# A change to a kernel

A Trainium2 kernel in Tile. Each change is traced through the code before it is run; then its result is given, and at the end why.

## The inputs

From the reference program:

~~~python
D_MODEL = 1024
BATCH = 1
SEQ = 1024
DEPTH = 1
DEC_BATCH = 8
DEC_SEQ = 1
PAST_LEN = 8192
PAGE_SIZE = 128
D_A = D_MODEL
CHUNK = 128
GW_A = 128
G_A = D_A // GW_A
D_B = D_MODEL
H_B = 16
BW_B = D_B // H_B
CONV_W = 4
C_RG = 8.0
EPS = 1e-6
SPLIT_SIZES = (D_A, D_A, D_A, D_B, D_B, D_MODEL, D_MODEL)
SPLIT_IDX = tuple(int(s) for s in np.cumsum(SPLIT_SIZES)[:-1])
D_IN = int(sum(SPLIT_SIZES))
kernel_name = "hybrid_gmlp_rglru_decoder_step"
_drawn_inputs = setup_inputs
def setup_inputs(seed: int = 0) -> dict:
    key = jax.random.key(seed)
    ks = jax.random.split(key, 24)
    f32 = jnp.float32
    n = lambda k, shape, s: jax.random.normal(k, shape, f32) * s
    a0 = jax.random.uniform(ks[19], (DEPTH, D_B), f32, 0.9, 0.999)
    p = a0 ** (1.0 / C_RG)
    lam = jnp.log(p) - jnp.log1p(-p)
    return {
        "x_prompt": n(ks[0], (BATCH, SEQ, D_MODEL), 1.0),
        "x_sample": n(ks[1], (DEC_BATCH, DEC_SEQ, D_MODEL), 1.0),
        "c_prompt": n(ks[2], (BATCH, D_MODEL), 1.0),
        "c_sample": n(ks[3], (DEC_BATCH, D_MODEL), 1.0),
        "state_rglru_h": n(ks[4], (DEPTH, DEC_BATCH, D_B), 0.5),
        "state_conv": n(ks[5], (DEPTH, DEC_BATCH, CONV_W - 1, D_B), 1.0),
        "w_ada": n(ks[6], (DEPTH, D_MODEL, 3 * D_MODEL), 0.5 * D_MODEL ** -0.5),
        "b_ada": n(ks[7], (DEPTH, 3 * D_MODEL), 0.01),
        "norm_g": 1.0 + n(ks[8], (DEPTH, D_MODEL), 0.05),
        "w_in": n(ks[9], (DEPTH, D_MODEL, D_IN), D_MODEL ** -0.5),
        "v_norm_g": 1.0 + n(ks[10], (DEPTH, D_A), 0.05),
        "w_s": n(ks[11], (DEPTH, G_A, CHUNK, CHUNK), CHUNK ** -0.5),
        "b_s": 1.0 + n(ks[12], (DEPTH, G_A, CHUNK), 0.1),
        "conv_w": n(ks[13], (DEPTH, CONV_W, D_B), CONV_W ** -0.5),
        "conv_b": n(ks[14], (DEPTH, D_B), 0.01),
        "w_rg_a": n(ks[15], (DEPTH, H_B, BW_B, BW_B), BW_B ** -0.5),
        "b_rg_a": n(ks[16], (DEPTH, D_B), 0.01),
        "w_rg_x": n(ks[17], (DEPTH, H_B, BW_B, BW_B), BW_B ** -0.5),
        "b_rg_x": n(ks[18], (DEPTH, D_B), 0.01),
        "lam": lam,
        "w_pa": n(ks[20], (DEPTH, D_A, D_MODEL), D_A ** -0.5),
        "w_pb": n(ks[21], (DEPTH, D_B, D_MODEL), D_B ** -0.5),
        "w_out": n(ks[22], (DEPTH, D_MODEL, D_MODEL), D_MODEL ** -0.5),
        "final_g": 1.0 + n(ks[23], (D_MODEL,), 0.05),
    }
def setup_inputs(seed=0):
    import zlib
    import numpy as np
    out = dict(_drawn_inputs(seed))
    spreads = {}
    factors = {'b_s': 4.782, 'b_rg_a': 31.678, 'b_rg_x': 8.0}
    for name, (base, spread) in spreads.items():
        noise = np.random.default_rng([zlib.crc32(name.encode()), seed]).standard_normal(out[name].shape)
        drawn = base * np.exp(spread * noise) if base else spread * noise
        out[name] = __import__('jax').numpy.asarray(drawn.astype(out[name].dtype))
    for name, factor in factors.items():
        out[name] = (out[name] * factor).astype(out[name].dtype)
    return out
~~~

## The kernel

This version passes the check below. Parts that the changes do not touch are left out, as marked.

~~~python
from contextlib import ExitStack
import concourse.bass as bass
import concourse.tile as tile
from concourse import mybir
from concourse.masks import make_identity
from concourse._compat import with_exitstack
F32 = mybir.dt.float32
F32R = mybir.dt.float32r
AF = mybir.ActivationFunctionType
ALU = mybir.AluOpType
P = 128
D = 1024
KT = D // P
NP = 1024
NS = 8
T = NP + NS
NT = NP // P
CH = T // 3
QW = T // 4
QP = NP // 4
HT = T // 2
HD = 512
NF = 2
EPS = 1e-6
EVAC_PRIO = 400
C_RG = 8.0
NSLOT = 36
O_U, O_V, O_GA, O_XB, O_GB, O_ZA, O_ZB = (i * D for i in range(7))
V_SH, V_SC, V_NG, V_CB, V_BE, V_BO, V_LAM, V_CW, V_END = 0, 8, 16, 24, 32, 40, 48, 56, 88
class InOrder:
    def __init__(self, tc, eng, on):
        self.tc, self.eng, self.on = tc, eng, on
    def __getattr__(self, name):
        f = getattr(self.eng, name)
        def call(*args, **kwargs):
            ins = f(*args, **kwargs)
            if self.on[0]:
                self.last = self.tc.keep_in_program_order(ins).ins
            return ins
        return call
# ... lines 41 to 75 left out
):
    nc = tc.nc
    in_order = [False]
    V, A, TE = (InOrder(tc, e, in_order) for e in (nc.vector, nc.scalar, nc.tensor))
    G, S = (InOrder(tc, e, in_order) for e in (nc.gpsimd, nc.sync))
    const = ctx.enter_context(tc.tile_pool(name="const", bufs=1))
    slots = ctx.enter_context(tc.tile_pool(name="slots", bufs=NSLOT))
    sml = ctx.enter_context(tc.tile_pool(name="sml", bufs=2))
    psp = [None]
    drm = ctx.enter_context(tc.tile_pool(name="drm", bufs=1, space=bass.MemoryType.DRAM))
    win = w_in[0]
    wada = w_ada[0]
    def ctile(shape, name, dt=F32):
        return const.tile(shape, dt, tag=name, name=name)
    def slot(name, shape=None, dt=F32):
        t = slots.tile([P, T], dt, tag="s", name=name)
# ... lines 92 to 102 left out
    def bank(name):
        if pairs_of_banks[0]:
            return pair_bank(name)[:, 0, :]
        return psp[0].tile([P, HD], F32, tag="ps", name=name)
    def pair_bank(name):
        return psp[0].tile([P, 2, HD], F32, tag="pp", name=name)
# ... lines 109 to 111 left out
    aux, wst = [None], [None]
    def new_phase(bufs=8):
        phase.close()
        pairs_of_banks[0] = bufs == 4
        psp[0] = phase.enter_context(
            tc.tile_pool(
                name="psp", bufs=bufs, space=bass.MemoryType.PSUM, reuse_waits="tile"
            )
        )
        for pool, name in ((wst, "wst"), (aux, "aux")):
            pool[0] = phase.enter_context(tc.tile_pool(name=name, bufs=4, reuse_waits="tile"))
    new_phase()
    def half_tile(name):
        return aux[0].tile([P, HT], F32, tag="fk", name=name, bufs=5 if pairs_of_banks[0] else 3)
    def tok8(tt):
        return tt // 2 * QW + tt % 2 * P
    def tok(tt):
        return (tt % 4) // 2 * QW + tt % 2 * P
    def split(hi, lo, src):
        A.activation(hi, src, AF.Copy)
        V.tensor_tensor(lo, src, hi.bitcast(F32), ALU.subtract)
    last_w = [None]
    def load_raw(name, shape, parts):
        raw = wst[0].tile(shape, F32, tag="raw", name=f"raw_{name}", bufs=4)
        for dst, src in parts(raw):
            last_w[0] = S.dma_start(out=dst, in_=src).ins
        return raw
    def load_split(name, shape, parts):
        raw = load_raw(name, shape, parts)
        hi = wst[0].tile(shape, F32R, tag="wf", name=f"hi_{name}", bufs=4)
        lo = wst[0].tile(shape, F32R, tag="wf", name=f"lo_{name}", bufs=4)
        split(hi[:], lo[:], raw[:])
        return hi, lo
    def load_w(name, w2d, col):
        return load_split(
            name,
            [P, KT, P],
            lambda r: [(r[:], w2d[:, col : col + P].rearrange("(k p) n -> p k n", p=P))],
        )
# ... lines 151 to 169 left out
    def warm(n):
        for _ in range(n):
            TE.matmul(wup[:, 0:P], ident, ident, start=True, stop=True)
    pre_act = ctile([P, 2], "pre_act")
    A.activation(pre_act, nhalf, AF.Silu)
    def inv_rms(name, ss, rows, n):
        ms = sml.tile([P, 8], F32, tag="ms", name=f"ms_{name}", bufs=4)
        rs = sml.tile([P, 8], F32, tag="rs", name=f"rs_{name}", bufs=4)
        V.tensor_scalar(ms[:rows, :n], ss, 1.0 / D, EPS, ALU.mult, ALU.add)
        G.tensor_tensor(
            rs[:rows, :n], ms[:rows, :n], nhalf[:rows, 0:1].broadcast_to([rows, n]), ALU.pow
        )
        return rs[:rows, :n]
    crow = sml.tile([72, P], F32, tag="rows", name="crow", bufs=5)
    nc.sync.dma_start(out=crow[0:64, :], in_=c_sample.rearrange("b (k p) -> (b k) p", p=P))
    nc.sync.dma_start(out=crow[64:72, :], in_=c_prompt.rearrange("b (k p) -> (b k) p", p=P))
    def ada_parts(kt, half):
        rows = wada[half * HD : (half + 1) * HD]
        return lambda r: [
            (
                r[:, :, j * P : (j + 1) * P],
                rows[:, j * D + kt * P : j * D + (kt + 1) * P].rearrange("(k p) n -> p k n", p=P),
            )
            for j in range(2)
        ]
    def ada_raw(kt):
        out = []
        for q in range(2):
            if kt < 8:
                raw = slot(f"raw_ada{kt}_{q}", [P, 4, 2 * P])
            else:
                raw = wst[0].tile([P, 4, 2 * P], F32, tag="raw", name=f"raw_ada{kt}_{q}", bufs=4)
            for dst, src in ada_parts(kt, q)(raw):
                last_w[0] = nc.sync.dma_start(out=dst, in_=src).ins
            out.append(raw)
        return out
    adas = {}
    def ada_hi(kt, q):
        hi = wst[0].tile([P, 4, 2 * P], F32R, tag="wf", name=f"hi_ada{kt}_{q}", bufs=4)
        A.activation(hi[:], adar[kt][q][:], AF.Copy)
        adas[kt, q] = [hi]
    def ada_lo(kt, q):
        lo = wst[0].tile([P, 4, 2 * P], F32R, tag="wf", name=f"lo_ada{kt}_{q}", bufs=4)
        V.tensor_tensor(lo[:], adar[kt][q][:], adas[kt, q][0][:].bitcast(F32), ALU.subtract)
        adas[kt, q].append(lo)
    def ada_split(kt, q):
        ada_hi(kt, q)
        ada_lo(kt, q)
# ... lines 218 to 230 left out
    def x_src(tt):
        return x_prompt[0, tt * P : (tt + 1) * P, :] if tt < NT else x_sample[:, 0, :]
    xts = {}
    def x_load(tt):
        if tt in (6, 7):
            xt = aux[0].tile([P, D], F32, tag="x", name=f"x{tt}", bufs=2)
        else:
            xt = slot(f"x{tt}", [P, D])[0 : P if tt < NT else NS]
        xts[tt] = xt
        if tt in (6, 7):
            with tc.issue_after(last_w[0]):
                last_w[0] = nc.sync.dma_start(out=xt, in_=x_src(tt)).ins
        else:
            last_w[0] = nc.sync.dma_start(out=xt, in_=x_src(tt)).ins
    xrs = {}
    def x_sq(tt):
        rows = P if tt < NT else NS
        ss = xrs[tt] = sml.tile([P, 1], F32, tag="ssx", name=f"ssx{tt}", bufs=4)[:rows]
        A.activation(junk[:rows], xts[tt], AF.Square, accum_out=ss)
    def x_ms(tt):
        xrs[tt] = inv_rms(f"x{tt}", xrs[tt], P if tt < NT else NS, 1)
    def x_rms(tt):
        x_sq(tt)
        x_ms(tt)
    def x_scale(tt, eng):
        eng.tensor_scalar(xts[tt], xts[tt], xrs[tt], None, ALU.mult)
    vec = ctile([P, V_END], "vec")
    def vec_load(eng, parts):
        a = parts[0][0]
        e = parts[-1][0] + parts[-1][1].shape[0] // P
        vrow = sml.tile([e - a, P], F32, tag="rows", name=f"vrow{a}", bufs=5)
# ... lines 262 to 282 left out
    def vec_fin(vrow, a, e):
        ps = bank(f"vec{a}")
        TE.transpose(ps[:, 0 : e - a], vrow, ident[0 : e - a, 0 : e - a])
        A.activation(vec[:, a:e], ps[:, 0 : e - a], AF.Copy)
# ... lines 287 to 290 left out
    def wv_raw(kt):
        raw = wvr[kt] = wst[0].tile([P, 2, HD], F32, tag="raw", name=f"raw_wv{kt}", bufs=4)
        for half in range(2):
            c0 = O_V + half * HD
            last_w[0] = nc.sync.dma_start(
                out=raw[:, half], in_=win[kt * P : (kt + 1) * P, c0 : c0 + HD]
            ).ins
# ... lines 298 to 307 left out
    def ada_mm(kt, q):
        if q == 0:
            adaps[kt] = bank(f"ada{kt}")
        ps = adaps[kt]
        for k in range(4):
            for j, w in enumerate(adas[kt, q]):
                TE.matmul(
                    ps[0:41, 0 : 2 * P],
                    scp[:, 4 * q + k, 0:41],
                    w[:, k, :],
                    start=(q == 0 and k == 0 and j == 0),
                    stop=(q == 1 and k == 3 and j == 1),
                )
    def ada_full(kt, q):
        if q == 0:
            adaps[kt] = bank(f"ada{kt}")
        for k in range(4):
            TE.matmul(
                adaps[kt][0:9, 0 : 2 * P],
                scf[:, 4 * q + k, 0:9],
                adar[kt][q][:, k, :],
                start=(q == 0 and k == 0),
                stop=(q == 1 and k == 3),
            )
    ats = {}
    def ada_at(kt):
        ps = adaps[kt]
        at = ats[kt] = sml.tile([9, 2, P], F32, tag="at", name=f"at{kt}", bufs=1)
        atv = at[:].rearrange("p j n -> p (j n)")
        if kt < NF:
            A.activation(atv, ps[0:9, 0 : 2 * P], AF.Copy)
        else:
            A.activation(atv, ps[32:41, 0 : 2 * P], AF.Copy)
            V.tensor_tensor(atv, ps[0:9, 0 : 2 * P], atv, ALU.add)
    def ada_ss(kt):
        ps, at = adaps[kt], ats[kt]
# ... lines 344 to 356 left out
    def make_ht(kt, t0, n):
        ps = bank(f"ht{kt}_{t0}")
        for j in range(n):
            TE.transpose(ps[:, j * P : (j + 1) * P], xts[t0 + j][:, kt * P : (kt + 1) * P], ident)
        return ps, kt, t0, n
    def h_tile(kt, half):
        if (kt, half) not in h:
            h[kt, half] = slots.tile([P, 2, HT], F32R, tag="s", name=f"h{kt}_{half}")
        return h[kt, half]
    def runs(t0, n):
        if n == 4 and t0 % 4 == 0:
            return [(0, n)]
        out, a = [], t0
        while a < t0 + n:
            b = min(t0 + n, a // 2 * 2 + 2)
            out.append((a - t0, b - a))
            a = b
        return out
    def put_h(ps, kt, t0, n, mid=None, *args):
        a8, s8 = av[:, kt, 8:9], sv[:, kt, 8:9]
        hf = sml.tile([P, HD], F32, tag="hf", name=f"hf{kt}_{t0}", bufs=1)[:, 0 : n * P]
# ... lines 378 to 397 left out
    def make_h(kt, t0, n):
        put_h(*make_ht(kt, t0, n))
    def make_hs():
        ps = bank("hts")
        for kt in range(KT):
            TE.transpose(
                ps[:, kt * NS : (kt + 1) * NS],
                xts[NT][:, kt * P : (kt + 1) * P],
                ident[0:NS, 0:NS],
            )
        pq = ps[:, 0 : KT * NS].rearrange("p (k b) -> p k b", k=KT)
        V.tensor_tensor(pq, pq, av[:, :, 0:8], ALU.mult)
        V.tensor_tensor(pq, pq, sv[:, :, 0:8], ALU.add)
        split(hsp[:, :, 0:8], hsp[:, :, 32:40], pq)
        for kt in range(KT):
            for half in range(2):
                hv = [
                    h[kt, half][:, j, :].rearrange("p (c x) -> p c x", c=2)[:, :, QP:QW]
                    for j in range(2)
                ]
                split(
                    hv[0],
                    hv[1],
                    pq[:, kt, 4 * half : 4 * half + 4].rearrange("p (c x) -> p c x", c=2),
                )
# ... lines 423 to 425 left out
    def wv_hi(kt, half):
        t = slot(f"wv{kt}_{half}", [P, 2, HD], F32R)
        wv[kt, half] = (t[:, 0], t[:, 1])
        return t[:, 0], wvr[kt][:, half]
    def wv_lo(kt, half):
        hi, lo = wv[kt, half]
        V.tensor_tensor(lo, wvr[kt][:, half], hi.bitcast(F32), ALU.subtract)
    def wv_split(kt, half):
        A.activation(*wv_hi(kt, half), AF.Copy)
        wv_lo(kt, half)
    def tok_mm(ps, xhl, whl, k, rows, c0, sl, passes=(0, 1, 2)):
        xh, xl = xhl
        wh, wl = whl
        for j in passes:
            a, b = ((xh, wh), (xh, wl), (xl, wh))[j]
            TE.matmul(
                ps[0:rows, 0 : sl.stop - sl.start],
                a[:, c0 : c0 + rows],
                b[:, sl],
                start=(k == 0 and j == 0),
                stop=(k == KT - 1 and j == 2),
            )
    def packed_mm(ps, pk, whl, k, sl):
        for j, b in enumerate(whl):
            TE.matmul(
                ps[0:41, 0 : sl.stop - sl.start],
                pk[:, k, 0:41],
                b[:, sl],
                start=(k == 0 and j == 0),
                stop=(k == KT - 1 and j == 1),
            )
    def unpack(dst, ps, n):
        A.activation(dst, ps[32 : 32 + n, :], AF.Copy)
        V.tensor_tensor(dst, ps[0:n, :], dst, ALU.add)
    h0s = slice(0, HD)
    vps = {}
    def v_mm(kt, tts, half):
        for tt in tts:
            if (tt, half) not in vps:
                vps[tt, half] = bank(f"v{tt}_{half}")
        for j in range(3):
            for tt in tts:
                ht = h[kt, tt // 4]
                hx = (ht[:, 0], ht[:, 1])
                tok_mm(vps[tt, half], hx, wv[kt, half], kt, P, tok(tt), h0s, (j,))
# ... lines 471 to 473 left out
    ada_full(0, 1)
    x_rms(0)
    A.activation(*wv_hi(0, 0), AF.Copy)
    ada_at(0)
    x_scale(0, V)
    warm(3)
    ada_ss(0)
# ... lines 481 to 484 left out
    wv_lo(0, 1)
    x_rms(1)
    v_mm(0, (0,), 0)
    x_scale(1, V)
    v_mm(0, (0,), 1)
    ada_full(1, 0)
# ... lines 491 to 506 left out
    x_load(3)
    x_scale(2, V)
    ada_split(2, 0)
    v_mm(1, (0, 1), 0)
# ... lines 511 to 529 left out
    v_mm(1, (2,), 1)
    ada_split(3, 1)
    for kt in range(2, KT):
        nx = kt + 1 < KT
        if kt == 2:
            v_mm(kt, (0, 1, 2), 0)
        if nx:
            ada_mm(kt + 1, 0)
            ada_mm(kt + 1, 1)
            ada_at(kt + 1)
            if kt + 2 < KT:
                ada_split(kt + 2, 0)
                ada_hi(kt + 2, 1)
# ... lines 543 to 553 left out
            if kt + 2 < KT:
                wv_raw(kt + 2)
            if kt + 3 < KT:
                adar[kt + 3] = ada_raw(kt + 3)
            if kt + 2 < 8:
                x_load(kt + 2)
        if kt < 7:
            x_rms(kt + 1)
            x_scale(kt + 1, G)
        else:
            for q in range(2):
                make_h(q, 4, 4)
        v_mm(kt, (1, 2) if kt == 2 else (0, 1, 2), 1)
    in_order[0] = False
    vl1 = vec_load(
        nc.sync,
# ... lines 570 to 579 left out
    vd = drm.tile([NP, D], F32, tag="vd", name="vd")
    def v_evac(tt, half, ps):
        st = half_tile(f"vst{tt}_{half}")[:, 0:HD]
        V.tensor_copy(st, ps)
        A.activation(junk[:, 0:HD], ps, AF.Square, accum_out=ssv[:, tt, half : half + 1])
        nc.sync.dma_start(out=vd[tt * P : (tt + 1) * P, half * HD : (half + 1) * HD], in_=st)
    vsr = slot("vsr", [P, D])[0:NS]
    def v_tile(tt, half):
        ps = bank(f"v{tt}_{half}")
        for k in range(KT):
            if tt < NT:
                ht = h[k, tt // 4]
                tok_mm(ps, (ht[:, 0], ht[:, 1]), wv[k, half], k, P, tok(tt), h0s)
            else:
                packed_mm(ps, hsp, wv[k, half], k, h0s)
        if tt < NT:
            v_evac(tt, half, ps)
        else:
            unpack(vsr[:, half * HD : (half + 1) * HD], ps, NS)
    for tt in range(3):
        v_evac(tt, 0, vps[tt, 0])
    for kt in range(KT):
# ... lines 602 to 606 left out
    for tt in range(4, 8):
        v_evac(tt, 0, vps[tt, 0])
    v_tile(4, 1)
    for k0 in range(0, KT, 4):
        ps = bank(f"ht3_{k0}")
        for j in range(4):
            c0 = (k0 + j) * P
# ... lines 614 to 616 left out
    x_load(8)
    x_rms(8)
    x_scale(8, G)
    v_tile(5, 1)
    v_tile(3, 0)
    make_hs()
    v_tile(6, 1)
    v_tile(8, 0)
    v_tile(8, 1)
    vss = ctile([P, 1], "vss")
    A.activation(junk[:NS], vsr, AF.Square, accum_out=vss[:NS])
    rvs = inv_rms("vs", vss[:NS], NS, 1)
    vgb = slot("vgb", [P, D])[0:NS]
    with tc.issue_after(last_w[0]):
# ... lines 631 to 636 left out
    def spatial_consts():
        ones1 = sml.tile([1, P], F32, tag="rows", name="ones1", bufs=5)
        G.memset(ones1, 1.0)
        vgr = sml.tile([KT, P], F32, tag="rows", name="vgr", bufs=5)
        w0r = sml.tile([1, KT], F32, tag="w0r", name="w0r", bufs=1)
        with tc.issue_after(last_w[0]):
            nc.sync.dma_start(out=vgr, in_=v_norm_g[0].rearrange("(k p) -> k p", p=P))
            nc.sync.dma_start(out=w0r, in_=w_s[0, :, 0, 0:1].rearrange("g o -> o g"))
        pst = bank("pst")
        TE.matmul(pst[:, 80 : 80 + KT], ones1, w0r, start=True, stop=True)
        for k in range(KT):
            TE.transpose(
                pst[:, k * NS : (k + 1) * NS], vsr[0:NS, k * P : (k + 1) * P], ident[0:NS, 0:NS]
            )
        TE.transpose(pst[:, 64 : 64 + KT], vgr, ident[0:KT, 0:KT])
        A.activation(w00, pst[:, 80 : 80 + KT], AF.Copy)
        A.activation(vst, pst[:, 0:64].rearrange("p (k b) -> p k b", k=KT), AF.Copy)
        A.activation(vgc, pst[:, 64 : 64 + KT], AF.Copy)
    HF = {}
    def x_forms(kp):
        a11, a21 = h[kp, 0], h[kp, 1]
        a12, a22 = h[kp + 4, 0], h[kp + 4, 1]
        f1 = slots.tile([P, 2, HT], F32, tag="s", name=f"f1_{kp}")
        f2 = slots.tile([P, 2, HT], F32, tag="s", name=f"f2_{kp}")
        f3 = slots.tile([P, 2, HT], F32, tag="s", name=f"f3_{kp}")
        for dst, a in ((f1[:, 1], a21), (f2[:, 1], a22), (f1[:, 0], a11), (f2[:, 0], a12)):
            G.tensor_tensor(dst, a[:, 0].bitcast(F32), a[:, 1].bitcast(F32), ALU.add)
        def form(name, src):
            t = slots.tile([P, 2, HT], F32R, tag="s", name=f"{name}_{kp}")
            split(t[:, 0], t[:, 1], src)
            HF[name, kp] = t
        V.tensor_tensor(f3[:, 0], f1[:, 1], f2[:, 1], ALU.add)
        form("S1", f3[:, 0])
        V.tensor_tensor(f3[:, 1], f3[:, 0], f1[:, 0], ALU.subtract)
        form("S2", f3[:, 1])
        V.tensor_tensor(f1[:, 1], f1[:, 0], f1[:, 1], ALU.subtract)
        form("S3", f1[:, 1])
        V.tensor_tensor(f2[:, 0], f2[:, 0], f3[:, 1], ALU.subtract)
        form("S4", f2[:, 0])
        HF["A11", kp], HF["A12", kp], HF["A22", kp] = a11, a12, a22
    ya, yb, mg = [], [], []
    sbs, xbs, scan_out = {}, {}, {}
    conv_out = {}
    def spill(tag):
        return [drm.tile([P, T], F32, tag=f"{tag}{m}", name=f"{tag}{m}") for m in range(KT)]
    yad, ybd, zad, zbd, mbd = (spill(n) for n in ("yad", "ybd", "zad", "zbd", "mbd"))
    ofm = ctile([P, 20, KT], "ofm")
    def q4(t):
        return t[:, 0:T].rearrange("p (q x) -> p q x", q=4)
    FORMS = ("p1", "p6", "p5", "p2", "p7", "p3", "p4")
    XOF = {"p1": "A11", "p6": "S2", "p5": "S1", "p2": "A12", "p7": "S3", "p3": "S4", "p4": "A22"}
    units = []
    for i in range(KT):
        units += [("R", i)] + [("G", i - 1)] * (i > 0) + [("Z", i)]
    units.append(("G", KT - 1))
    pairs = {"R": (O_XB, O_GB), "Z": (O_ZA, O_ZB), "G": (O_U, O_GA)}
    wr, wfs = {}, {}
    def load_unit(u):
        kind, m = u
        out = []
        for j, off in enumerate(pairs[kind]):
            raw = wst[0].tile([P, 2, HD], F32, tag="raw", name=f"raw_{kind}{m}_{j}", bufs=4)
            c0 = off + m * P
            last_w[0] = S.dma_start(
                out=raw[:].rearrange("p a (k n) -> p (a k) n", n=P),
                in_=win[:, c0 : c0 + P].rearrange("(k p) n -> p k n", p=P),
            ).ins
            out.append(raw)
        wr[u] = out
    def sums(u, f):
        rx, ry = wr[u][0:2]
        first = u == units[0]
        if f == ("p4" if first else "p6"):
            t = wst[0].tile([P, 2, HD], F32, tag="wt", name=f"wt_{u[0]}{u[1]}", bufs=1)
            wr[u].append(t)
            G.tensor_tensor(t[:, 0], ry[:, 0], rx[:, 0], ALU.subtract)
            G.tensor_tensor(t[:, 1], ry[:, 1], t[:, 0], ALU.subtract)
            if first:
                t4 = half_tile("wt4")[:, 0:HD]
                wr[u].append(t4)
                G.tensor_tensor(t4, rx[:, 1], t[:, 1], ALU.subtract)
        elif f == "p7":
            G.tensor_tensor(ry[:, 0], ry[:, 1], ry[:, 0], ALU.subtract)
        elif f == "p4":
            t = wr[u][2]
            G.tensor_tensor(t[:, 1], rx[:, 1], t[:, 1], ALU.subtract)
    def prep(u, f):
        rx, ry = wr[u][0:2]
        src = {
            "p1": lambda: rx[:, 0],
            "p2": lambda: rx[:, 1],
            "p3": lambda: ry[:, 1],
            "p7": lambda: ry[:, 0],
            "p5": lambda: wr[u][2][:, 0],
            "p6": lambda: wr[u][2][:, 1],
            "p4": lambda: wr[u][3] if u == units[0] else wr[u][2][:, 1],
        }[f]()
        w = wst[0].tile([P, 2, HD], F32R, tag="wf", name=f"wf_{u[0]}{u[1]}{f}", bufs=3)
# ... lines 735 to 754 left out
    def h2(t):
        return t.rearrange("p (c x) -> p c x", c=2)
    FIRST = ("p1", "p4", "p2", "p6", "p5", "p7", "p3")
    stages = [(u, f) for u in units for f in (FIRST if u == units[0] else FORMS)]
    later = []
    side = {}
    def ahead(n, step):
        if n < len(stages):
            step(*stages[n])
    def unit(n0, u, use):
        name = f"{u[0]}{u[1]}"
# ... lines 766 to 770 left out
        def copy_out(key, src):
            t[key] = half_tile(f"{key}_{name}")
            A.activation(h2(t[key][:]), src, AF.Copy)
# ... lines 774 to 807 left out
    t1s, t3s, zys, zxs = {}, {}, {}, {}
    def use_g(m):
        def use(which, half, src):
            sl = slice(half * HT, (half + 1) * HT)
            if which == "x":
                d = h2(t3s[m][:, sl])
                V.tensor_tensor(d, src, d, ALU.mult)
            else:
                if half == 1:
                    t1s[m] = slot(f"t1_{m}")
                return t1s[m][:, sl]
        return use
    def silu(t):
        A.activation(t, t, AF.Silu)
    def z_store(out, half, d):
        S.dma_start(out=out[:, half * HT : (half + 1) * HT], in_=d[:])
    def z_late(m, step):
        if step == 0:
            z_x(m, 0, zxs.pop(m))
            return
        for half, d in zys[m][step - 1 : step]:
            A.activation(d[:], d[:], AF.Sigmoid)
            later.append(lambda half=half, d=d: z_store(zbd[m], half, d))
    def use_z(m):
        zys[m] = []
        def use(which, half, src):
            if which == "y":
                zys[m].append((half, src))
                return src[:]
            if half == 0:
                zxs[m] = src
            else:
                z_x(m, 1, src)
        return use
    def z_x(m, half, src):
        d = half_tile(f"za{m}_{half}")
        A.activation(h2(d[:]), src, AF.Sigmoid)
        later.append(lambda: z_store(zad[m], half, d))
# ... lines 846 to 868 left out
    def v_load(g):
        vg = slot(f"vg{g}", [P, NT, P])
        S.dma_start(
            out=vg,
            in_=vd[:, g * P : (g + 1) * P].rearrange("(n p) c -> p n c", p=P),
        )
        wsr = aux[0].tile([P, 2, P], F32, tag="c1", name=f"wsr{g}", bufs=2)
        S.dma_start(out=wsr[:, 0], in_=w_s[0, g])
        S.dma_start(out=wsr[:, 1], in_=b_s[0, g].partition_broadcast(P))
        vn[g] = {"v": vg, "w": wsr}
    def v_mask(g):
        wsr = vn[g]["w"]
        G.affine_select(
            out=wsr[:, 0],
            in_=wsr[:, 0],
            pattern=[[-1, P]],
            compare_op=ALU.is_ge,
            fill=0.0,
            base=0,
            channel_multiplier=1,
        )
    def v_scale(g):
        vg = vn[g]["v"]
        vf = vg
        V.tensor_tensor(
            vf,
            vf,
            rsv[:].rearrange("p (j o) -> p j o", o=1).broadcast_to([P, NT, P]),
            ALU.mult,
        )
    def v_hi(g):
        vnh = slot(f"vnh{g}", [P, NT, P], F32R)
        A.activation(vnh, vn[g]["v"], AF.Copy)
        vn[g]["h"] = vnh
    def v_lo(g):
        vg, vnh = vn[g]["v"], vn[g]["h"]
        vnl = vn[g]["l"] = slot(f"vnl{g}", [P, NT, P], F32R)
        V.tensor_tensor(vnl, vg, vnh.bitcast(F32), ALU.subtract)
    def v_wst(g):
        wsr = vn[g]["w"]
        ps = pair_bank(f"wst{g}")
        TE.transpose(ps[:, 0, 0:P], wsr[:, 0], ident)
        def fin():
            wsb = aux[0].tile([P, 2, P], F32R, tag="c2", name=f"wsb{g}", bufs=1)
            split(wsb[:, 0], wsb[:, 1], ps[:, 0, 0:P])
            vn[g]["b"] = wsb
        later.append(fin)
    def sp_mm(g, pr):
        vnl, wsr, vnh, wsb = (vn[g][k] for k in "lwhb")
        wcat = wsb[:].rearrange("p a t -> p (a t)")
        bsb = wsr[:, 1]
        ps = pair_bank(f"sp{g}_{pr}")
        for b in range(2):
            for j in range(2):
# ... lines 923 to 932 left out
        def fin():
# ... lines 934 to 946 left out
            if pr == 0:
# ... lines 948 to 954 left out
                )
        later.append(fin)
    def y_a(g):
        V.tensor_tensor(t3s[g][:], t3s[g][:], t1s[g][:], ALU.mult)
        later.append(lambda: S.dma_start(out=yad[g], in_=t3s[g]))
    def col(off, i):
        return vec[:, off + i : off + i + 1]
# ... lines 962 to 967 left out
    def load_rgconsts():
        strow = sml.tile([64, P], F32, tag="rows", name="strow", bufs=5)
        srow = [sml.tile([96, P], F32, tag="rows", name=f"srow{j}", bufs=5) for j in range(2)]
        scv = state_conv[0].rearrange("b w (k p) -> (b w k) p", p=P)
        with tc.issue_after(last_w[0]):
            nc.sync.dma_start(
                out=strow, in_=state_rglru_h[0].rearrange("b (k p) -> (b k) p", p=P)
            )
            for j in range(2):
                nc.sync.dma_start(out=srow[j], in_=scv[j * 96 : (j + 1) * 96, :])
            nc.sync.dma_start(out=conv_sample[0, :, 0:2, :], in_=state_conv[0, :, 1:3, :])
        rgrows.extend([strow, srow])
    def do_rgconsts():
        strow, srow = rgrows
        pss = bank("pss")
        TE.transpose(pss[:, 0:64], strow, ident[0:64, 0:64])
        for j in range(2):
            TE.transpose(pss[:, 64 + 96 * j : 160 + 96 * j], srow[j], ident[0:96, 0:96])
        A.activation(sth, pss[:, 0:256], AF.Copy)
        stv = sth[:, 64:256].rearrange("p (b w k) -> p w k b", b=NS, w=3)
        def taps(off):
            return (
                vec[:, off : off + KT].rearrange("p (k o) -> p k o", o=1).broadcast_to([P, KT, NS])
            )
        V.tensor_tensor(pre, stv[:, 0], taps(V_CW), ALU.mult)
        for k in (1, 2):
            V.tensor_tensor(stv[:, k], stv[:, k], taps(V_CW + 8 * k), ALU.mult)
        V.tensor_tensor(pre, pre, taps(V_CB), ALU.add)
        for k in (1, 2):
            V.tensor_tensor(pre, pre, stv[:, k], ALU.add)
        lamv = vec[:, V_LAM : V_LAM + KT]
        le = ctile([P, KT], "le")
        A.activation(le, lamv, AF.Abs)
        A.activation(le, le, AF.Exp, scale=-1.0)
        l1 = ctile([P, KT], "l1")
        V.tensor_scalar(l1, le, 2.0, None, ALU.add)
        V.reciprocal(l1, l1)
        V.tensor_tensor(l1, l1, le, ALU.mult)
        l2 = ctile([P, KT], "l2")
        V.tensor_tensor(l2, l1, l1, ALU.mult)
        l3 = ctile([P, KT], "l3")
        V.tensor_scalar(l3, l2, 1.0 / 15, 1.0 / 13, ALU.mult, ALU.add)
        for n in (11, 9, 7, 5, 3, 1):
            V.tensor_tensor(l3, l3, l2, ALU.mult)
            V.tensor_scalar(l3, l3, 1.0 / n, None, ALU.add)
        V.tensor_tensor(l3, l3, l1, ALU.mult)
        V.tensor_scalar(l3, l3, 2.0, None, ALU.mult)
        V.tensor_scalar(l2, lamv, -1.0, 0.0, ALU.mult, ALU.max)
        V.tensor_tensor(l3, l3, l2, ALU.add)
        V.tensor_scalar(crg, l3, C_RG, None, ALU.mult)
        V.tensor_scalar(ncrg, l3, -C_RG, None, ALU.mult)
    rgw = {}
    def load_rg(i):
        t = rgw[i] = aux[0].tile([P, 4, 64], F32, tag="c1", name=f"rgw{i}", bufs=2)
        for wr_, order in ((w_rg_a, (0, 3)), (w_rg_x, (1, 2))):
            for hd, c in enumerate(order):
                for r in (0, 64):
                    S.dma_start(out=t[r : r + 64, c, :], in_=wr_[0, 2 * i + hd])
    def rg_split(i):
        bdt = aux[0].tile([P, 2, 2 * P], F32R, tag="c3", name=f"bdt{i}", bufs=1)
        split(bdt[:, 0], bdt[:, 1], rgw[i][:].rearrange("p c j -> p (c j)"))
        rgw[i] = [bdt[:, j].rearrange("p (g n) -> p g n", g=2) for j in range(2)]
    def conv(i, half, taps):
        if half == 0 and taps[0] == 0:
            conv_out[i] = [slot(f"xc{i}")]
        xx, xc = xbs[i], conv_out[i][0]
        c0 = half * HD
        d = xc[:, c0 : c0 + HD]
        for k in taps:
            x = xx[:, c0 + k : c0 + k + HD]
            if k == 0:
                A.activation(d, x, AF.Identity, bias=col(V_CB, i), scale=col(V_CW, i))
            else:
                V.scalar_tensor_tensor(d, x, col(V_CW + 8 * k, i), d, ALU.mult, ALU.add)
    def conv_s(i):
        xx, xc = xbs[i], conv_out[i][0]
        V.scalar_tensor_tensor(
            xc[:, NP:T], ofm[:, 12:20, i], col(V_CW + 24, i), pre[:, i, :], ALU.mult, ALU.add
        )
        V.tensor_copy(ofm[:, 1:4, i], xx[:, NP : NP + 3])
    def conv_split(i, hd):
        xc = conv_out[i][0]
        xt = slot(f"x{'eo'[hd]}{i}", dt=F32R)
        conv_out[i].append(xt)
        r, q = (slice(0, 64), slice(64, P))[:: 1 - 2 * hd]
        A.activation(xt[r], xc[r], AF.Copy)
        V.tensor_tensor(xt[q], xc[r], xt[r].bitcast(F32), ALU.subtract)
    gates = {}
    def gate(i, hd, c):
        xt = conv_out[i][1 + hd]
        if i not in gates:
            gates[i] = (slot(f"r{i}"), slot(f"ig{i}"))
        ps = pair_bank(f"rg{i}_{hd}_{c}")
        for b in range(2):
            c0 = (2 * c + b) * QW
            for j, wb in enumerate(rgw[i]):
                TE.matmul(
                    ps[:, b, 0:QW],
# ... lines 1066 to 1070 left out
        def fin():
            to = slice(64 * hd, 64 * hd + 64)
            for g in range(2):
                rows = slice(64 * (g ^ hd), 64 * (g ^ hd) + 64)
                A.activation(
                    h2(gates[i][g][to, c * HT : (c + 1) * HT]),
                    ps[rows, :, 0:QW],
                    AF.Sigmoid,
                    bias=vec[rows, (V_BE, V_BO)[hd] + i : (V_BE, V_BO)[hd] + i + 1],
                )
        later.append(fin)
    def chain(i, step):
        xc = conv_out[i][0]
        r, ig = gates[i]
        if step == "tanh":
            scan_out[i] = slot(f"th{i}")
            A.activation(scan_out[i], r, AF.Tanh, scale=crg[:, i : i + 1])
            return
        th = scan_out[i]
        if step == "in":
            V.tensor_tensor(ig[:], ig[:], xc[:], ALU.mult)
        elif step == "exp":
            A.activation(r, r, AF.Exp, scale=ncrg[:, i : i + 1])
        elif step == "sq":
            sq = scan_out[i, "sq"] = slot(f"sq{i}")
            A.activation(sq, r, AF.Square)
        elif step == "mul":
            sq = scan_out[i, "sq"]
            V.scalar_tensor_tensor(th[:], sq[:], 1.0, th[:], ALU.add, ALU.mult)
        elif step == "sqrt":
            A.activation(th, th, AF.Sqrt)
        elif step == "gin":
            V.tensor_tensor(ig[:], th[:], ig[:], ALU.mult)
        elif step == "scan":
            V.tensor_tensor_scan(th[:, 0:NP], r[:, 0:NP], ig[:, 0:NP], 0.0, ALU.mult, ALU.add)
        elif step == "end":
            V.tensor_tensor(th[:, NP:T], r[:, NP:T], h0v[:, i, :], ALU.mult)
            V.tensor_tensor(th[:, NP:T], th[:, NP:T], ig[:, NP:T], ALU.add)
            V.tensor_copy(ofm[:, 0:1, i], th[:, NP - 1 : NP])
            V.tensor_copy(ofm[:, 4:12, i], th[:, NP:T])
    def y_rnn(i):
        gr, th = scan_out[i, "g"], scan_out[i]
        g4 = q4(gr)
        V.tensor_tensor(
            g4[:, :, 0:QP], g4[:, :, 0:QP], th[:, 0:NP].rearrange("p (q x) -> p q x", q=4), ALU.mult
        )
        V.tensor_tensor(
            g4[:, :, QP:QW], g4[:, :, QP:QW], th[:, NP:T].rearrange("p (q x) -> p q x", q=4), ALU.mult
        )
        later.append(lambda: S.dma_start(out=ybd[i], in_=gr))
    def do_states(_, w):
        pso = [bank(f"pso{j}") for j in range(2)]
        orow = [sml.tile([96, P], F32, tag="rows", name=f"orow{j}", bufs=5) for j in range(2)]
        ofv = ofm[:].rearrange("p q k -> p (q k)")
        for j, (a, n) in enumerate(((0, 96), (96, 64))):
            TE.transpose(pso[j][0:n, 0:P], ofv[:, a : a + n], ident)
            A.activation(orow[j][0:n, :], pso[j][0:n, 0:P], AF.Copy)
        for dst, a, n in (
            (h_prompt[0].rearrange("b (k p) -> (b k) p", p=P), 0, 8),
            (conv_prompt[0, 0].rearrange("w (k p) -> (w k) p", p=P), 8, 24),
            (h_sample[0].rearrange("b (k p) -> (b k) p", p=P), 32, 64),
        ):
            nc.sync.dma_start(out=dst, in_=orow[0][a : a + n, :])
        for b in range(NS):
            nc.sync.dma_start(
                out=conv_sample[0, b, 2].rearrange("(k p) -> k p", p=P),
                in_=orow[1][b * 8 : b * 8 + 8, :],
            )
    pg = []
    gts = {}
    def do_gate(k, w):
        if k == 0:
            pg.extend((bank("pg0"), bank("pg1")))
        for j, wj in enumerate(w):
            for half in range(2):
                TE.matmul(
# ... lines 1147 to 1152 left out
        if k == KT - 1:
            gsm = gts["s"] = slot("gsm", [P, D])[0:9]
            gbc = gts["p"] = slot("gbc", [P, D])
            grow = drm.tile([1, D], F32, tag="grow", name="grow")
# ... lines 1157 to 1162 left out
            nc.sync.dma_start(out=gbc, in_=grow[0].partition_broadcast(P))
    def y_load(name, src, out, k):
        yr = slot(f"{name}r{k}")
        S.dma_start(out=yr, in_=src[k])
        out.append(yr)
    def y_split(name, out, k):
        yh, yl = slot(f"{name}h{k}", dt=F32R), slot(f"{name}l{k}", dt=F32R)
        split(yh, yl, out[k])
        out[k] = (yh, yl)
    def do_pb(m, w):
        sb = slot(f"sb{m}")
        with tc.issue_after(last_w[0]):
            nc.sync.dma_start(out=sb, in_=zbd[m])
        for ps, sl in product(f"pb{m}", w, yb):
            V.tensor_tensor(sb[:, sl], ps, sb[:, sl], ALU.mult)
        nc.sync.dma_start(out=mbd[m], in_=sb)
    def do_pa(m, w):
# ... lines 1180 to 1190 left out
        split(hv[0], hv[1], sv_)
        mg.append((mh, ml))
    ops = [("pb", m) for m in range(KT)]
    for m in range(KT):
        ops += [("gate", 2 * m), ("gate", 2 * m + 1)] * (m < 4) + [("pa", m)]
    wsrc = {"pa": (w_pa[0], 0), "pb": (w_pb[0], 0)}
    todo = list(ops)
    loaded = []
    ready = {}
    def fetch_load():
        if not todo:
            return
        kind, i = todo.pop(0)
        if kind == "gate":
            raw = load_raw(
                f"gate{i}", [P, D], lambda r: [(r[:], wada[i * P : (i + 1) * P, 2 * D : 3 * D])]
            )
        else:
            w2d, off = wsrc[kind]
            raw = load_raw(
                f"{kind}{i}",
                [P, KT, P],
                lambda r: [
                    (r[:], w2d[:, i * P : (i + 1) * P].rearrange("(k p) n -> p k n", p=P))
                ],
            )
        loaded.append((kind, i, raw))
    def fetch_split():
        if not loaded:
            return
        kind, i, raw = loaded.pop(0)
        if kind == "gate":
            hi, lo = (slot(f"gw{i}_{j}", [P, D], F32R) for j in range(2))
        elif kind == "pb" and i < 2:
            hi, lo = (slot(f"pb{i}_{j}", [P, KT, P], F32R) for j in range(2))
        else:
            hi, lo = (
                wst[0].tile([P, KT, P], F32R, tag="wf", name=f"{kind}{i}_{j}", bufs=4) for j in range(2)
# ... lines 1229 to 1232 left out
    new_phase(bufs=4)
    load_unit(units[0])
    v_tile(7, 1)
    for kp in range(3):
        x_forms(kp)
    for n in range(4):
        ahead(n, sums)
    for n in range(2):
        ahead(n, prep)
    v_tile(3, 1)
    x_forms(3)
    spatial_consts()
    do_rgconsts()
    ssv1 = ctile([P, NT], "ssv1")
    V.tensor_tensor(ssv1, ssv[:, :, 0], ssv[:, :, 1], ALU.add)
    rsv = ctile([P, NT], "rsv")
    V.tensor_copy(rsv, inv_rms("v", ssv1[:], P, NT))
    load_rg(0)
    def do(f, *args):
        return lambda: f(*args)
    def plan(i, n):
        def at(t, f, *args):
            side.setdefault(n + t, []).append(do(f, *args))
        z = 14 if i else 7
        at(5, conv, i, 0, (0, 1))
        at(6, conv, i, 0, (2, 3))
        at(6, rg_split, i)
        at(7, conv, i, 1, (0, 1, 2))
        at(8, conv, i, 1, (3,))
        at(8, conv_s, i)
        at(8, conv_split, i, 0)
        at(10, gate, i, 0, 0)
        at(9, conv_split, i, 1)
        at(11, gate, i, 0, 1)
        at(12, gate, i, 1, 0)
        at(13, gate, i, 1, 1)
        side.setdefault(n + 15 + 2 * (i == 0), []).append(lambda: silu(scan_out[i, "g"]))
        if i > 0:
            spatial(i - 1, n + 7, {1: 6}.get(i, 0))
            side.setdefault(n + 15, []).append(lambda: silu(t1s[i - 1]))
            at(17, y_a, i - 1)
        steps = ("tanh", "in", "exp", "sq", "mul", "sqrt", "gin", "scan", "end")
        when = (14, 15, 16, 17, 18, 18, 19, 20, 22) if i else (14, 15, 15, 16, 16, 16, 17, 18, 19)
        for t, step in zip(when, steps):
            at(t, chain, i, step)
        at(when[-1] + (i > 0), y_rnn, i)
        for step in range(3):
            at(z + 5 + step, z_late, i, step)
        if i + 1 < KT:
            at(9, load_rg, i + 1)
    def spatial(g, n, late=0):
        def at(t, f, *args):
            side.setdefault(n + t + late, []).append(do(f, *args))
        at(-9, v_load, g)
        at(-7, v_mask, g)
        at(-7, v_wst, g)
        at(-7, v_scale, g)
        at(-7, v_hi, g)
        at(-6, v_lo, g)
        at(-4, sp_mm, g, 0)
        at(-3, sp_mm, g, 1)
    start = 0
    for i in range(KT):
        plan(i, start)
        start += 21 if i else 14
    spatial(KT - 1, start, 4)
    for k in range(KT):
        side.setdefault(start + k // 2, []).append(do(y_load, "yb", ybd, yb, k))
        side.setdefault(start + 3 + k // 2, []).append(do(y_split, "yb", yb, k))
    side.setdefault(start + 1, []).extend([do(fetch_load), do(fetch_load)])
    for n in (4, 5):
        side.setdefault(start + n, []).insert(0, do(fetch_split))
    users = {"R": use_r, "Z": use_z, "G": use_g}
    for n, u in enumerate(units):
        if n == 1:
            in_order[0] = True
        if n + 1 < len(units):
            load_unit(units[n + 1])
        unit(7 * n, u, users[u[0]](u[1]))
    for step in later:
        step()
    later.clear()
    in_order[0] = False
    silu(t1s[KT - 1])
    y_a(KT - 1)
    later.pop()()
    in_order[0] = False
    new_phase()
    wo = {}
    def wo_load(k):
        raw = load_raw(f"wo{k}", [P, D], lambda r: [(r[:], w_out[0][k * P : (k + 1) * P, :])])
        hi, lo = slot(f"woh{k}", [P, D], F32R), slot(f"wol{k}", [P, D], F32R)
        split(hi[:], lo[:], raw[:])
        wo[k] = (hi, lo)
    acts = {"pa": do_pa, "pb": do_pb, "gate": do_gate}
    for kind, i in ops:
        fetch_load()
        if (kind, i) != ("pb", 0):
            fetch_split()
        if (kind, i) == ("pb", 1):
            do_states(0, None)
        if kind == "pb" and i > 1:
            for k in {2: (0,), 3: (1,), 4: (2,), 5: (3,), 6: (4, 5), 7: (6, 7)}[i]:
                y_load("ya", yad, ya, k)
                y_split("ya", ya, k)
        if (kind, i) == ("pa", KT - 1):
            for k in range(2):
# ... lines 1340 to 1347 left out
    def y_dst(tt):
        return y_prompt[0, tt * P : (tt + 1) * P, :] if tt < NT else y_sample[:, 0, :]
    def halves(step):
        return [slice(c, c + step) for c in range(0, D, step)]
    xr, ssq = {}, {}
    def residual(tt, ps, sl, n):
        rows = P if tt < NT else NS
        if tt not in xr:
            xr[tt] = aux[0].tile([P, D], F32, tag="xr", name=f"xr{tt}", bufs=3)[0:rows]
            with tc.issue_after(last_w[0]):
                nc.sync.dma_start(out=xr[tt], in_=x_src(tt))
            ssq[tt] = sml.tile([P, 4], F32, tag="sso", name=f"sso{tt}", bufs=4)
# ... lines 1360 to 1376 left out
        else:
            ms = sml.tile([P, 1], F32, tag="ms", name=f"ms_o{tt}", bufs=4)[0:rows]
            rs = sml.tile([P, 1], F32, tag="rs", name=f"rs_o{tt}", bufs=4)[0:rows]
# ... lines 1380 to 1383 left out
    def finish(tt):
        rs = ssq[tt]
        c = 640
        V.tensor_scalar(xr[tt][:, 0:c], xr[tt][:, 0:c], rs, None, ALU.mult)
        A.activation(xr[tt][:, c:D], xr[tt][:, c:D], AF.Copy, scale=rs)
        for sl in (slice(0, c), slice(c, D)) if tt < NT else (slice(0, D),):
            nc.sync.dma_start(out=y_dst(tt)[:, sl], in_=xr[tt][:, sl])
# ... lines 1391 to 1416 left out
_INS = [
# ... lines 1418 to 1421 left out
_OUTS = [
# ... lines 1423 to 1425 left out
def kernel(**inputs):
# ... lines 1427 to 1430 left out
    arrays, args = {}, []
    for name in _INS:
        a = np.ascontiguousarray(inputs[name])
        arrays[f"in_{name}_dram"] = a
        args.append(
            nc.dram_tensor(
# ... lines 1437 to 1439 left out
    for i, shape in enumerate(_OUTS):
        args.append(nc.dram_tensor(f"out_{i}_dram", shape, F32, kind="ExternalOutput").ap())
# ... lines 1442 to 1446 left out
~~~

## The check

Each version is built for the chip and then run in the instruction-level simulator with its race detector on. The run must end, and the outputs must be finite and agree with the reference within bounds. A version can fail by a data race, a semaphore race, a deadlock, NaN or inf, wrong values, a read of memory that it has not written, or a refusal by the build. The simulator fills memory that was never written with NaN and refuses most reads of bytes that still belong to an earlier tile. Tile gives a tile its slot at its first write; tiles of one tag take their slots in the order in which the code first writes them, while other ready work may be reordered; a deadlock over slots is found when the kernel is built.

## Change 1, to the kernel above

~~~diff
--- before.py
+++ after.py
@@ -533,6 +533,9 @@
         nx = kt + 1 < KT
         if kt == 2:
             v_mm(kt, (0, 1, 2), 0)
+        if kt == 6:
+            x_rms(7)
+            x_scale(7, V)
         if nx:
             ada_mm(kt + 1, 0)
             ada_mm(kt + 1, 1)
@@ -557,10 +560,10 @@
                 adar[kt + 3] = ada_raw(kt + 3)
             if kt + 2 < 8:
                 x_load(kt + 2)
-        if kt < 7:
+        if kt < 6:
             x_rms(kt + 1)
             x_scale(kt + 1, G)
-        else:
+        elif kt == 7:
             for q in range(2):
                 make_h(q, 4, 4)
         v_mm(kt, (1, 2) if kt == 2 else (0, 1, 2), 1)
@@ -620,8 +623,8 @@
     v_tile(5, 1)
     v_tile(3, 0)
     make_hs()
+    v_tile(8, 0)
     v_tile(6, 1)
-    v_tile(8, 0)
     v_tile(8, 1)
     vss = ctile([P, 1], "vss")
     A.activation(junk[:NS], vsr, AF.Square, accum_out=vss[:NS])
@@ -642,7 +645,7 @@
         with tc.issue_after(last_w[0]):
             nc.sync.dma_start(out=vgr, in_=v_norm_g[0].rearrange("(k p) -> k p", p=P))
             nc.sync.dma_start(out=w0r, in_=w_s[0, :, 0, 0:1].rearrange("g o -> o g"))
-        pst = bank("pst")
+        pst = consts_pair[:, 0]
         TE.matmul(pst[:, 80 : 80 + KT], ones1, w0r, start=True, stop=True)
         for k in range(KT):
             TE.transpose(
@@ -686,9 +689,11 @@
     FORMS = ("p1", "p6", "p5", "p2", "p7", "p3", "p4")
     XOF = {"p1": "A11", "p6": "S2", "p5": "S1", "p2": "A12", "p7": "S3", "p3": "S4", "p4": "A22"}
     units = []
-    for i in range(KT):
-        units += [("R", i)] + [("G", i - 1)] * (i > 0) + [("Z", i)]
+    units += [("R", 0), ("Z", 0), ("Z", 1)]
+    for i in range(1, KT):
+        units += [("R", i), ("G", i - 1)] + [("Z", i + 1)] * (i + 1 < KT)
     units.append(("G", KT - 1))
+    pos = {u: 7 * n for n, u in enumerate(units)}
     pairs = {"R": (O_XB, O_GB), "Z": (O_ZA, O_ZB), "G": (O_U, O_GA)}
     wr, wfs = {}, {}
     def load_unit(u):
@@ -979,7 +984,7 @@
         rgrows.extend([strow, srow])
     def do_rgconsts():
         strow, srow = rgrows
-        pss = bank("pss")
+        pss = consts_pair[:, 1]
         TE.transpose(pss[:, 0:64], strow, ident[0:64, 0:64])
         for j in range(2):
             TE.transpose(pss[:, 64 + 96 * j : 160 + 96 * j], srow[j], ident[0:96, 0:96])
@@ -1117,7 +1122,10 @@
         V.tensor_tensor(
             g4[:, :, QP:QW], g4[:, :, QP:QW], th[:, NP:T].rearrange("p (q x) -> p q x", q=4), ALU.mult
         )
-        later.append(lambda: S.dma_start(out=ybd[i], in_=gr))
+        if i + 1 < KT:
+            later.append(lambda: S.dma_start(out=ybd[i], in_=gr))
+        else:
+            yb.append(gr)
     def do_states(_, w):
         pso = [bank(f"pso{j}") for j in range(2)]
         orow = [sml.tile([96, P], F32, tag="rows", name=f"orow{j}", bufs=5) for j in range(2)]
@@ -1241,6 +1249,7 @@
         ahead(n, prep)
     v_tile(3, 1)
     x_forms(3)
+    consts_pair = pair_bank("consts")
     spatial_consts()
     do_rgconsts()
     ssv1 = ctile([P, NT], "ssv1")
@@ -1250,56 +1259,56 @@
     load_rg(0)
     def do(f, *args):
         return lambda: f(*args)
-    def plan(i, n):
-        def at(t, f, *args):
-            side.setdefault(n + t, []).append(do(f, *args))
-        z = 14 if i else 7
-        at(5, conv, i, 0, (0, 1))
-        at(6, conv, i, 0, (2, 3))
-        at(6, rg_split, i)
-        at(7, conv, i, 1, (0, 1, 2))
-        at(8, conv, i, 1, (3,))
-        at(8, conv_s, i)
-        at(8, conv_split, i, 0)
-        at(10, gate, i, 0, 0)
-        at(9, conv_split, i, 1)
-        at(11, gate, i, 0, 1)
-        at(12, gate, i, 1, 0)
-        at(13, gate, i, 1, 1)
-        side.setdefault(n + 15 + 2 * (i == 0), []).append(lambda: silu(scan_out[i, "g"]))
+    def at(t, f, *args):
+        side.setdefault(t, []).append(do(f, *args))
+    def silu_of(tiles, k):
+        silu(tiles[k] if tiles is t1s else tiles[k, "g"])
+    def recurrent(i):
+        n = pos["R", i]
+        at(n + 5, conv, i, 0, (0, 1))
+        at(n + 6, conv, i, 0, (2, 3))
+        at(n + 6, rg_split, i)
+        at(n + 7, conv, i, 1, (0, 1, 2))
+        at(n + 8, conv, i, 1, (3,))
+        at(n + 8, conv_s, i)
+        at(n + 8, conv_split, i, 0)
+        at(n + 10, gate, i, 0, 0)
+        at(n + 9, conv_split, i, 1)
+        at(n + 11, gate, i, 0, 1)
+        at(n + 12, gate, i, 1, 0)
+        at(n + 13, gate, i, 1, 1)
+        at(n + 15, silu_of, scan_out, i)
         if i > 0:
-            spatial(i - 1, n + 7, {1: 6}.get(i, 0))
-            side.setdefault(n + 15, []).append(lambda: silu(t1s[i - 1]))
-            at(17, y_a, i - 1)
+            at(n + 15, silu_of, t1s, i - 1)
+            at(n + 17, y_a, i - 1)
         steps = ("tanh", "in", "exp", "sq", "mul", "sqrt", "gin", "scan", "end")
-        when = (14, 15, 16, 17, 18, 18, 19, 20, 22) if i else (14, 15, 15, 16, 16, 16, 17, 18, 19)
+        last = i + 1 == KT
+        when = (14, 15, 15, 16, 16, 16, 17, 18, 19) if last else (14, 15, 16, 17, 18, 18, 19, 20, 22)
         for t, step in zip(when, steps):
-            at(t, chain, i, step)
-        at(when[-1] + (i > 0), y_rnn, i)
+            at(n + t, chain, i, step)
+        at(n + 20 + 3 * (not last), y_rnn, i)
+        if i + 1 < KT:
+            at(n + 9, load_rg, i + 1)
+    def spatial(g, n):
+        at(n - 9, v_load, g)
+        at(n - 7, v_mask, g)
+        at(n - 7, v_wst, g)
+        at(n - 7, v_scale, g)
+        at(n - 7, v_hi, g)
+        at(n - 6, v_lo, g)
+        at(n - 4, sp_mm, g, 0)
+        at(n - 3, sp_mm, g, 1)
+    for i in range(KT):
+        recurrent(i)
+        spatial(i, pos["G", i])
         for step in range(3):
-            at(z + 5 + step, z_late, i, step)
-        if i + 1 < KT:
-            at(9, load_rg, i + 1)
-    def spatial(g, n, late=0):
-        def at(t, f, *args):
-            side.setdefault(n + t + late, []).append(do(f, *args))
-        at(-9, v_load, g)
-        at(-7, v_mask, g)
-        at(-7, v_wst, g)
-        at(-7, v_scale, g)
-        at(-7, v_hi, g)
-        at(-6, v_lo, g)
-        at(-4, sp_mm, g, 0)
-        at(-3, sp_mm, g, 1)
-    start = 0
-    for i in range(KT):
-        plan(i, start)
-        start += 21 if i else 14
-    spatial(KT - 1, start, 4)
-    for k in range(KT):
-        side.setdefault(start + k // 2, []).append(do(y_load, "yb", ybd, yb, k))
-        side.setdefault(start + 3 + k // 2, []).append(do(y_split, "yb", yb, k))
-    side.setdefault(start + 1, []).extend([do(fetch_load), do(fetch_load)])
+            at(pos["Z", i] + 5 + step, z_late, i, step)
+    start = pos["G", KT - 1]
+    for k in range(KT - 1):
+        at(start + k // 2, y_load, "yb", ybd, yb, k)
+        at(start + 3 + k // 2, y_split, "yb", yb, k)
+    at(start + 1, fetch_load)
+    at(start + 1, fetch_load)
     for n in (4, 5):
         side.setdefault(start + n, []).insert(0, do(fetch_split))
     users = {"R": use_r, "Z": use_z, "G": use_g}
@@ -1313,6 +1322,7 @@
         step()
     later.clear()
     in_order[0] = False
+    y_split("yb", yb, KT - 1)
     silu(t1s[KT - 1])
     y_a(KT - 1)
     later.pop()()
~~~

### Trace

1. Hunks in order.
   - Loop `kt`: `x_rms(7)` and `x_scale(7, V)` move to the top of `kt == 6`; this touches x7 (tag "x", bufs 2), `ssx`, `ms`, `rs`.
   - `v_tile(8, 0)` goes before `v_tile(6, 1)`: PSUM banks, `vsr`.
   - `pst` and `pss` become the halves of one `consts_pair` (tag "pp").
   - `units` is reordered, Z1 to Z7 each two places earlier; `pos` is new.
   - `y_rnn(7)` keeps `gr` in `yb` instead of storing it to `ybd[7]`.
   - `plan` becomes `recurrent` and `spatial` without `late`; chain times change for i=0 and i=7.
   - `y_load` and `y_split` run for k<7; `y_split(7)` comes after the loop. Tags affected: "s" (36 slots), "pp", "c1", "c2", "c3", "fk".

2. x7. `x_load(kt + 2)` at kt=5 creates `xts[7]`, so kt=6 finds it. x1 to x6 are still scaled through `if kt < 6`, whose last trip makes x6. The readers `make_h(q, 4, 4)` stay at kt=7. `x_scale(7, V)` is an SBUF `tensor_scalar`, legal on VectorE. The raw tag does not tie up: `wv_raw(7)` reuses the slot of wv3, consumed trips before. Closed.

3. `v_tile(8, 0)` reads `hsp` and wv. `make_hs()` writes `hsp` first and still precedes it. `vsr` is read only after both halves. Closed.

4. `consts_pair = pair_bank("consts")` runs before either function is called, so the closures resolve. `consts_pair[:, 0]` and `[:, 1]` are [P, 512] fp32, one 2 KiB bank each. Could a start flag in one disturb the other? The Trainium skill says a first matmul clears bits over the bank that holds its output and only that bank. The two users sit in two banks, and within `pst` every write is its own finished group on separate columns. Closed.

5. Unit positions: R0=0, Z0=7, Z1=14, R1=21, G0=28, Z2=35, R2=42. For i≥1, R_i=21i, G_{i-1}=21i+7, Z_{i+1}=21i+14. The end is R7=147, G6=154, G7=161; 24 units make stages 0 to 167. The latest side entries are `y_rnn(7)` at 147+20=167 and `y_split` k=6 at 161+3+3=167. Nothing falls past 167.

6. Names. `silu_of(t1s, i-1)` at R_i+15 follows G_{i-1}, which fills R_i+7 to R_i+13. `z_late` keeps Z+5 to Z+7. `sp_mm` runs at G−4 and G−3, before `use_g` needs `t3s`. Is `yb` in order? Loads append k=0..6 at stages 161 to 164; `yb.append(gr)` comes at 167, giving index 7. `y_split("yb", yb, KT - 1)` follows the flush of `later`. `gr` has the layout that was formerly stored and reloaded, so its values agree. Closed.

7. i=7 chain: tanh 161, in and exp 162, sq/mul/sqrt 163, gin 164, scan 165, end 166, product 167; silu of g at 162. Within 163, list order is sq, mul, sqrt, as the old i=0 had. `do_states` still comes later. i=0 now uses the steady times, ending with `y_rnn` at 23; `conv(1, …)` starts at 26. Closed.

8. Tag "c1", two slots: rgw0, rgw1 (9), wsr0 (19), rgw2 (30), wsr1 (40), …, rgw7 (135), wsr6 (145), wsr7 (152). Suspicion: wsr7 at 152 comes before `rg_split(7)` at 153 has read rgw7. wsr6 is last used by the fin of `sp_mm(6, 1)`, issued at 151. Were wsr7 to wait for rgw7 instead, the sync queue would stand until stage 153. `load_unit(G6)` was issued before stage 147, so ScalarE and VectorE reach the split without needing a later load. No printed line closes a cycle. "c2" and "c3", one slot each, have finished readers: wsb6 at 151 against wsb7 from 154; bdt6 at 139 against bdt7 at 153.

9. Tag "fk": Z0 is followed by Z1, a new neighbour. `use_z` keeps the unit's y tiles, then `z_late` at 12 to 14 releases them through stores. Before, R followed Z with the same generic `copy_out`; long life begins only later in Z1. Parts of `unit` are left out, but the printed lines show no larger start demand.

10. Tag "s". Seven tiles for each of four kp stay in `HF`: 28 of 36, leaving 8. Steady trip over R_i+11 and R_i+12: g, xc, xe, xo, r, ig, t3, t1 make at most 8, exactly full. This matches the old steady spacing, which passes, and middle trips keep it.

11. The start: vg0 at 19, vnh0 at 21, vnl0 at 22 meet r0, ig0, th0, g0. That is at most 7 with vg0 alive, and 6 after `v_lo`. R1's xb and g then arrive much as in a steady trip. Closed.

12. The end: `spatial(7, 161)` lost its late 4, and no Z stands between G6 and G7. vg7 is at 152, vnh7 at 154, vnl7 at 155; `sp_mm` at 157 and 158, the stages of `gate(7, 0, 0)` and `gate(7, 0, 1)`. Live at 156: g, t3_6, xc, vnh7, vnl7, xe, xo, which is 7. The fin of gate 157 wants r (8) and ig (9); t3_7 and t1_6 follow. Demand passes 8. The old code at stage 24 also paired a gate with an `sp_mm`, but with the second one, so vnh and vnl were going free; this case is new.

13. Does the excess hang? ig waits for xe, whose last reader is `gate(7, 0, 1)` on TensorE at 158, or for vnh7/vnl7, read last by `sp_mm(7, 1)`. TensorE needs a "pp" pair out of four. Gate 157 and sp 157 are held; product 158 takes one, and gate 158 takes the pair of product 157 once it is evacuated. The p2 result goes through `use_g` "x", a VectorE multiply. If that is issued before the blocked fins, gate 158 runs, xe frees, ig gets its slot, gate 157's pair frees, sp 158 runs, and vnh7 and vnl7 free two more slots for t3_7 and t1_6. The weights of 158 were prepared ahead. So a stall that resolves is the likely reading. The evacuation order in `unit` and the fin of `sp_mm` are left out; the cycle cannot be shown.

14. From 161 each G7 stage ends the use of four HF tiles (p1 frees A11, p6 frees S2). At 166 roughly 6 chain and G tiles, 13 yb tiles and 4 fetched halves make 23, against 8+20 freed or free. `y_load` at 161 may wait for the p1 matmuls, which do not depend on it. Closed.

15. Weighing. Names, order, PSUM flags and values hold on the printed lines, and Tile draws the dependencies, so no race appears. The riskiest place is slot demand at 157 and 158, where ig is a ninth tile; the TensorE readers at 158 release xe, vnh7 and vnl7, provided a PSUM pair is free. A build-time deadlock there is the main alternative. The forecast is a pass, with moderate confidence.

Verdict before the run: it passes the check (chance of passing: 62 in 100).

### Result

The version deadlocked.

~~~text
DeadlockException: Deadlock detected!
Tile wt_G7_7436 (needed by I-7437, InstTensorTensor from kernel.py::36) is waiting for a slot of tag 'wt' of pool 'wst' (bufs=1); all of that tag's slots are held by wt_G6_7149.
Tile ig7_7385 (needed by I-7426, InstActivation from kernel.py::36) is waiting for a slot of tag 's' of pool 'slots' (bufs=36); all of that tag's slots are held by S1_0_1382, S1_1_1405, S1_2_1428, S1_3_1491, S2_0_1386, S2_1_1409, S2_2_1432, S2_3_1495, S3_0_1390, S3_1_1413, S3_2_1436, S3_3_1499, S4_0_1394, S4_1_1417, S4_2_1440, S4_3_1503, gr7_7185, h0_0_177, h1_0_242, h2_0_346, h3_0_411, h4_0_493, h4_1_892, h5_0_578, h5_1_914, h6_0_663, h6_1_936, h7_0_741, h7_1_958, r7_7384, t3_6_7140, vnh7_7279, vnl7_7319, xc7_7194, xe7_7316, xo7_7352.
Tile rg7_0_1_7439 (needed by I-7440, InstMatmult from kernel.py::36) is waiting for a slot of tag 'pp' of pool 'psp' (bufs=4); all of that tag's slots are held by b_G6_7240, c_G6_7241, rg7_0_0_7386, sp7_0_7391.
If the tiles on a line above must be live at the same time, raise bufs= for their tag or give some of them another tag.
  line 1452, in kernel: with tile.TileContext(nc) as tc:
~~~

## Trying a fix

Steps 12 and 13 found it: `ig7` is the ninth tile beside 28 HF tiles; 36 `s` slots are held. `xe7` needs `rg7_0_1`, but `b_G6`, `c_G6`, `rg7_0_0`, `sp7_0` hold all four `pp` pairs. Group 7's spatial work must start later; `wt_G7` is likely secondary.

~~~diff
--- before.py
+++ after.py
@@ -1291,12 +1291,13 @@
             at(n + 9, load_rg, i + 1)
     def spatial(g, n):
-        at(n - 9, v_load, g)
-        at(n - 7, v_mask, g)
-        at(n - 7, v_wst, g)
-        at(n - 7, v_scale, g)
-        at(n - 7, v_hi, g)
-        at(n - 6, v_lo, g)
-        at(n - 4, sp_mm, g, 0)
-        at(n - 3, sp_mm, g, 1)
+        load, mask, hi, lo, mm = (-9, -7, -7, -6, -4) if g + 1 < KT else (-2, 0, 1, 1, 2)
+        at(n + load, v_load, g)
+        at(n + mask, v_mask, g)
+        at(n + mask, v_wst, g)
+        at(n + mask, v_scale, g)
+        at(n + hi, v_hi, g)
+        at(n + lo, v_lo, g)
+        at(n + mm, sp_mm, g, 0)
+        at(n + mm + 1, sp_mm, g, 1)
     for i in range(KT):
         recurrent(i)
~~~

`vg7` at 159 can take the slot of `xe7`; `th7` at 161 makes eight tiles. `vnh7` and `vnl7` at 162 follow the p1 matmuls of G7, which free four A11 tiles. The products at 163 and 164 have the offsets that group 0 had before the change. The left-out evacuation order remains the main risk, with `t3_7` now made late and the `yb` tiles competing for the freed slots; a pass is likelier than not. Chance of passing: 77 in 100.

The patched version passed the check.

The run shows that a later start for group 7 is enough; it does not show that no other cure would do. The patched version was not run on a chip. The patch cures the fault for the check. It gives up the earlier start of that group's spatial work, whose products now fall inside G7. No run tested the separate offsets of `v_hi`, `v_lo` and `sp_mm` alone. That `t3_7` is made late rests on left-out lines. The printed code shows no second place to mend.

## Why change 1 failed

The rule comes from the code and the message: tiles that wait for each other's readers have to fit the slots together, and a TensorE reader that frees one needs a PSUM pair as well. Here the `fin` of `gate(7, 0, 0)` has to write `ig7` before the pair `rg7_0_0` is free, and `ig7` can have the slot of `xe7` only after `gate(7, 0, 1)`, which itself needs a pair. Why the other three pairs are not given back rests on left-out lines. Before the change, `late` 4 put group 7's `sp_mm` at 161 and 162, after its gates. The other groups have theirs at R+3 and R+4 of the next recurrent unit, clear of the gates at R+10 to R+13.

On a chip. The build stops while the instructions are being ordered, so no program exists and nothing reaches a chip.

The trace in hindsight. Step 12 found the place and counted rightly. Step 13 went wrong: it rested on "If that is issued before the blocked fins, gate 158 runs" and called a resolving stall "the likely reading". It assumed that gate 158 would get a product's pair while the fin of gate 157 was blocked. The message shows both b_G6 and c_G6 still held. Their numbers, 7240 and 7241, come before vnh7_7279, which `v_hi` names at stage 154, so they were likely opened together by then and held over several stages.

There was warning already: step 13 itself had all four pairs claimed, both ways of freeing a slot lead through TensorE work that needs another pair, and `in_order` keeps a later evacuation from passing a blocked one on its engine. Step 12 had rightly called this meeting new. Step 15 repeated the unproved escape, "provided a PSUM pair is free". The patched version takes the meeting away instead of relying on that escape.

To carry over. When a schedule change moves work to other stages, lay its slot holders and PSUM pairs beside the work now at the same stages. If demand exceeds the slots, do not assume an evacuation that frees one can pass the blocked instruction on an engine kept in program order.
